# A change to a kernel

A Trainium2 kernel in raw Bass. Each change is traced through the code before it is run; then its result is given, and at the end why.

## The inputs

From the reference program:

~~~python
D_MODEL = 1024
BATCH = 1
SEQ = 1024
DEPTH = 2
N_META = 16
GRID_W = 64
N_MIXERS = 3
RMS_EPS = 1e-6
NA_HEADS = 16
NA_HEAD_DIM = D_MODEL // NA_HEADS
WIN_H = 8
WIN_W = 16
COL_QBLOCK = WIN_W
COL_KBLOCK = 2 * WIN_W
GQA_Q_HEADS = 16
GQA_KV_HEADS = 4
GQA_HEAD_DIM = D_MODEL // GQA_Q_HEADS
Q_BLOCK = 128
ROPE_THETA = 10000.0
ML_HEADS = 4
ML_QK_DIM = D_MODEL // (2 * ML_HEADS)
ML_V_DIM = D_MODEL // ML_HEADS
ML_CHUNK = 64
FFN_RAW = -(-8 * D_MODEL // 3)
FFN_HIDDEN = -(-FFN_RAW // 256) * 256
kernel_name = 'hybrid_natten_gqa_mlstm_encoder'
_drawn_inputs = setup_inputs
def setup_inputs(seed: int = 0) -> dict:
    key = jax.random.key(seed)
    ks = jax.random.split(key, 24)
    f32 = jnp.float32
    n_a = len(range(0, DEPTH, N_MIXERS))
    n_b = len(range(1, DEPTH, N_MIXERS))
    n_c = len(range(2, DEPTH, N_MIXERS))
    def w(k, shape, fan_in):
        return jax.random.normal(k, shape, f32) * (fan_in ** -0.5)
    def gain(k, shape):
        return 1.0 + 0.05 * jax.random.normal(k, shape, f32)
    gqa_cols = (GQA_Q_HEADS + 2 * GQA_KV_HEADS) * GQA_HEAD_DIM
    ml_cols = 2 * ML_HEADS * ML_QK_DIM + 2 * ML_HEADS * ML_V_DIM + 4 * ML_HEADS
    ib = 0.1 * jax.random.normal(ks[15], (n_c, 2, ML_HEADS), f32)
    fb = jnp.linspace(3.0, 6.0, ML_HEADS, dtype=f32) + 0.1 * jax.random.normal(ks[16], (n_c, 2, ML_HEADS), f32)
    c_gate_bias = jnp.stack([ib[:, 0], fb[:, 0], ib[:, 1], fb[:, 1]], axis=1)
    return {
        'x': jax.random.normal(ks[0], (BATCH, SEQ, D_MODEL), f32),
        'meta_tokens': jax.random.normal(ks[1], (N_META, D_MODEL), f32),
        'norm_mix': gain(ks[2], (DEPTH, D_MODEL)),
        'norm_ffn': gain(ks[3], (DEPTH, D_MODEL)),
        'norm_final': gain(ks[4], (D_MODEL,)),
        'a_w_qkv': w(ks[5], (n_a, D_MODEL, 3 * D_MODEL), D_MODEL),
        'a_rel_bias': 0.5 * jax.random.normal(ks[6], (n_a, NA_HEADS, 2 * WIN_H - 1, 2 * WIN_W - 1), f32),
        'a_meta_bias': 0.1 * jax.random.normal(ks[7], (n_a, NA_HEADS, N_META), f32),
        'a_w_o': w(ks[8], (n_a, D_MODEL, D_MODEL), D_MODEL),
        'b_w_qkv': w(ks[9], (n_b, D_MODEL, gqa_cols), D_MODEL),
        'b_q_norm': gain(ks[10], (n_b, GQA_HEAD_DIM)),
        'b_k_norm': gain(ks[11], (n_b, GQA_HEAD_DIM)),
        'b_w_o': w(ks[12], (n_b, D_MODEL, D_MODEL), D_MODEL),
        'c_w_in': w(ks[13], (n_c, D_MODEL, ml_cols), D_MODEL),
        'c_gate_bias': c_gate_bias,
        'c_out_norm': gain(ks[14], (n_c, ML_HEADS * ML_V_DIM)),
        'c_w_o': w(ks[17], (n_c, ML_HEADS * ML_V_DIM, D_MODEL), ML_HEADS * ML_V_DIM),
        'ffn_w1': w(ks[18], (DEPTH, D_MODEL, FFN_HIDDEN), D_MODEL),
        'ffn_w3': w(ks[19], (DEPTH, D_MODEL, FFN_HIDDEN), D_MODEL),
        'ffn_w2': w(ks[20], (DEPTH, FFN_HIDDEN, D_MODEL), FFN_HIDDEN),
    }
def setup_inputs(seed=0):
    import zlib
    import numpy as np
    out = dict(_drawn_inputs(seed))
    spreads = {}
    factors = {'norm_mix': 3.271, 'a_meta_bias': 8.0, 'b_q_norm': 8.0, 'b_k_norm': 8.0}
    for name, (base, spread) in spreads.items():
        noise = np.random.default_rng([zlib.crc32(name.encode()), seed]).standard_normal(out[name].shape)
        drawn = base * np.exp(spread * noise) if base else spread * noise
        out[name] = __import__('jax').numpy.asarray(drawn.astype(out[name].dtype))
    for name, factor in factors.items():
        out[name] = (out[name] * factor).astype(out[name].dtype)
    return out
~~~

## The kernel

This version passes the check below. Parts that the changes do not touch are left out, as marked.

~~~python
from contextlib import ExitStack
import numpy as np
import concourse.bass as bass
from concourse import mybir
from concourse.alu_op_type import AluOpType as ALU
F32 = mybir.dt.float32
F32R = mybir.dt.float32r
BF16 = mybir.dt.bfloat16
ACT = mybir.ActivationFunctionType
AX = mybir.AxisListType
P = 128
D = 1024
KC = D // P
GRID = 1024
META = 16
T = GRID + META
NB = 3
CW = 348
TP = NB * CW
TW = 9 * P
ROWS, COLS = 16, 64
HR = ROWS // 2
CB = 16
NJ = COLS // CB
WIN_R, WIN_C = 8, 16
WC = 32
# ... lines 27 to 29 left out
SN = (WR + 1) * WC
KN = (ROWS + 2) * COLS
HD = 64
# ... lines 33 to 36 left out
HID = 2816
FIT = HID // (2 * P)
EPS = 1e-6
NEG = 1e30
# ... lines 41 to 52 stand in the diff
L_AT = [17, 28, 39, 48, 58]
# ... lines 54 to 60 stand in the diff
    return ap.rearrange("p (b c) -> p b c", b=NB)
def gqa_order():
    order = []
    for g in range(NG + 1):
        new, old = g < NG, g > 0
# ... lines 66 to 72 left out
def build(nc, A, C, out):
    es = ExitStack()
    with es:
        def sem(name):
            return es.enter_context(nc.semaphore(name))
        def sb(name, shape, dt, stack=None):
            return (stack or es).enter_context(nc.sbuf_tensor(name, shape, dt))
        h_spill = nc.dram_tensor("h_spill", (P, KC, TP), F32, kind="Internal").ap()
        o_spill = nc.dram_tensor("o_spill", (P, KC, TP), F32, kind="Internal").ap()
        qkv_spill = nc.dram_tensor("qkv_spill", (NG + 1, P, 3, TP), F32, kind="Internal").ap()
        bias_rows = nc.dram_tensor("bias_rows", (NH, CB, ARR, EW), F32, kind="Internal").ap()
        PS = es.enter_context(nc.psum_tensor("PS", [P, 8, 512], F32))
        D0, D1 = 0, 3
        OB = (5, 3)
        uh = sb("uh", [P, KC, TP], F32R)
        ul = sb("ul", [P, KC, TP], F32R)
# ... lines 89 to 91 left out
        rstd = sb("rstd", [P, TP], F32)
        ssq = sb("ssq", [P, TP], F32)
        ident = sb("ident", [P, P], F32)
        ones = sb("ones", [P, P], F32)
# ... lines 96 to 112 left out
        with ExitStack() as st:
            keys = sb("keys", [P, KN], F32, st)
            vals = sb("vals", [P, TP], F32, st)
            qs = sb("qs", [P, 2, TW], F32R, st)
# ... lines 117 to 130 left out
            mb_raw = sb("mb_raw", [P, NH * META], F32, st)
            otmp = sb("otmp", [64, 512], F32, st)
            ob = sb("ob", [P, TP], F32, st)
            small = sb("small", [P, 3, 4], F32, st)
        with ExitStack() as st:
            cosb = sb("cosb", [P, TP], F32, st)
            sinb = sb("sinb", [P, TP], F32, st)
            selb = sb("selb", [P, 3, P], F32, st)
            bcb = sb("bcb", [P, 3, P], F32, st)
            rotb = sb("rotb", [P, P], F32, st)
            gnb = sb("gnb", [P, 2], F32, st)
            tq = sb("tq", [P, 2, 3, TP], F32, st)
# ... lines 143 to 149 stand in the diff
            ulf = ul[:, :, :].rearrange("p k t -> p (k t)")
            qh = [sb("qh0", [P, QW], F32R, st)[:, :], uhf[:, 0:QW]]
# ... lines 152 to 168 stand in the diff
        s_raw = [sem("raw_slot0_loaded"), sem("raw_slot1_loaded")]
        s_rawk = [sem("raw_slot0_k_loaded"), sem("raw_slot1_k_loaded")]
        s_whi = sem("weight_hi_made")
        s_wrd = sem("weight_ready")
# ... lines 173 to 180 left out
        s_ssq = sem("squares_summed")
        s_st = sem("stat_done")
        s_rt = sem("root_taken")
        s_rs = sem("rstd_ready")
# ... lines 185 to 191 stand in the diff
        s_xra = sem("x_bank6_read")
        s_xrb = sem("x_bank7_read")
        s_pad = sem("pad_zeroed")
        s_silu = sem("silu_made")
# ... lines 196 to 198 left out
        s_hld = sem("h_loaded")
# ... lines 200 to 215 left out
        w_kv = w_qkv_b[:, :, NH * HD:].rearrange("p k (s c) -> p k s c", s=2)
# ... lines 217 to 249 left out
        s_gmem = sem("gqa_float_memory_cleared")
        s_gz = sem("gqa_operands_cleared")
        s_gsq = sem("qk_squared")
# ... lines 253 to 287 stand in the diff
            def fetch(n, slot, src):
                if not (isinstance(n, int) and n < 2):
                    sp.wait_ge(s_wrd, n - 1)
                if len(src.shape) == 4:
                    dst = wraw[:, slot, :].rearrange("p (k s c) -> p k s c", s=2, c=HD)
                    sp.dma_start(dst[:, :, 0, :], src[:, :, 0, :]).then_inc(s_rawk[slot], 16)
                    sp.dma_start(dst[:, :, 1, :], src[:, :, 1, :]).then_inc(s_raw[slot], 16)
                    return
                dst = wraw[:, slot, 0:src.shape[1] * P].rearrange("p (k c) -> p k c", c=P)
                sp.dma_start(dst, src).then_inc(s_raw[slot], 16)
# ... lines 298 to 307 left out
            def fetch_ffn(l):
                fetch_up(U_FF[l], l, 0)
                with sp.Fori(0, FIT - 1) as i:
# ... lines 311 to 313 left out
            def fetch_wo(l, m0=0):
                with sp.Fori(m0, KC) as m:
# ... lines 316 to 324 left out
            sp.dma_start(ident[:, :], C["ident"]).then_inc(s_id, 16)
# ... lines 326 to 328 left out
            sp.dma_start(xt[0:META, 8, :], A["meta_tokens"]).then_inc(s_xl[8], 16)
# ... lines 330 to 370 left out
        def _(po):
# ... lines 372 to 412 left out
            def strips():
                for j in range(NJ):
                    dst = vt[:, 4 * j:4 * j + 4, :].rearrange("p a (b c) -> p (a b) c", c=WC)
                    for b in range(NJ):
                        lo, hi = max(K0[j], CB * b), min(K0[j] + WC, CB * b + CB)
                        if lo < hi:
                            src = vals[:, 256 * b:256 * b + 256].rearrange("p (r c) -> p r c", c=CB)
# ... lines 420 to 422 left out
            def make_strips(p, part, parts):
# ... lines 424 to 430 left out
                for dst, src in jobs[part::parts]:
                    nc.gpsimd.tensor_copy(dst, src).then_inc(s_vs, 1)
            def tile_bias(p, u):
                hd, v = u // 9, u % 9
                if v == 0:
                    po.wait_ge(s_bload[hd], 32 * HR * (p + 1))
                po.wait_ge(s_mbp, p + 1)
                po.wait_ge(s_sb, TILES * p + max(u - 2, 0))
                j, x = v // 2, v % 2
                if v == 8:
                    nc.gpsimd.tensor_tensor(bm[:, u % 3, 0:WC], mbp[:, hd, 0, :], ones[:, 0:WC],
                                            ALU.mult).then_inc(s_bm, 1)
                    return
                o, m_at = (0, WR * WC) if x else (WC, 0)
                nc.gpsimd.tensor_tensor(
# ... lines 446 to 448 left out
                    ALU.subtract).then_inc(s_bm, 1)
                nc.gpsimd.tensor_copy(bm[:, u % 3, m_at:m_at + WC], mbp[:, hd, j % 2, :]).then_inc(s_bm, 1)
            def attend_pair(p, more):
# ... lines 452 to 463 left out
                if more:
                    po.wait_ge(s_bm, 34 * p + 34)
                    split(6 * p + 11, 1, 3 * p + 6)
                    pair_meta_bias(p + 1)
            po.wait_ge(s_mbn, 2)
# ... lines 469 to 471 left out
            with po.Fori(0, NPAIR - 1) as p:
# ... lines 473 to 477 left out
            with po.Fori(0, NG - 1) as g:
                split_pair(6 * g + (U_GQ + 2), 3 * g + (U_GQ // 2 + 1))
                split_pair(6 * g + (U_GQ + 4), 3 * g + (U_GQ // 2 + 2), kv=g)
                split_pair(6 * g + (U_GQ + 6), 3 * g + (U_GQ // 2 + 3))
            split_pair(6 * NG + (U_GQ - 4), 3 * NG + (U_GQ // 2 - 2))
            split_pair(6 * NG + (U_GQ - 2), 3 * NG + (U_GQ // 2 - 1), kv=NG - 1)
# ... lines 484 to 510 stand in the diff
        def _(pe):
            def unit(n, slot, set_, xh, xl, ks_, first, last):
                pe.wait_ge(s_wrd, n + 1)
                for i, k in enumerate(ks_):
                    a, b = wh[:, slot, P * i:P * i + P], wl[:, slot, P * i:P * i + P]
                    for ti, (w, x) in enumerate(((a, xh), (a, xl), (b, xh))):
                        for c in range(NB):
                            mm = nc.tensor.matmul(
# ... lines 519 to 521 left out
                mm.then_inc(s_un, 1)
# ... lines 523 to 527 left out
            def spread(set_, w, x):
                for c in range(NB):
                    mm = nc.tensor.matmul(PS[:, set_ + c, 0:CW], w, x[:, c * CW:(c + 1) * CW],
                                          start=True, stop=True)
                return mm
            def stat(k):
# ... lines 534 to 536 left out
                spread(D1, ones[:, :], ssq[:, :]).then_inc(s_st, 1)
# ... lines 538 to 568 left out
            for i in range(9):
                n = P if i < 8 else META
                pe.wait_ge(s_xl[i], 16)
                for f in range(2):
                    if i:
                        pe.wait_ge(s_xrb if f else s_xra, i)
                    for c in range(4):
                        k = 4 * f + c
                        mm = nc.tensor.transpose(PS[:, 6 + f, c * n:(c + 1) * n],
# ... lines 578 to 583 left out
            def filler(n, c, need):
# ... lines 585 to 590 left out
                for ti, (w, x) in enumerate(((a, uhc), (a, ulc), (b, uhc))):
                    for bk in range(NB):
                        mm = nc.tensor.matmul(PS[:, D0 + bk, 0:CW], w, x[c][:, bk * CW:(bk + 1) * CW],
# ... lines 594 to 597 left out
            def attend_pair(p, more):
                g = 3 * p + G_NA
                dense(6 * p + 4, D0, uhc, ulc, g + 2)
                def scores(u):
                    hd, v = u // 9, u % 9
                    pe.wait_ge(s_sb, TILES * p + max(u - 1, 0))
                    for i, k in enumerate((k3[hd], l3[hd])):
                        if v < 8:
                            j, x = v // 2, v % 2
                            mm = nc.tensor.matmul(PS[:, 6 + u % 2, 0:SN], qs[:, hd, P * v:P * v + P],
                                                  k[:, 5 * x:5 * x + WR + 1, K0[j]:K0[j] + WC],
                                                  start=(i == 0), stop=(i == 1))
                        else:
                            mm = nc.tensor.matmul(PS[:, 6 + u % 2, 0:WC], qs[:, hd, GRID:GRID + P],
                                                  k[:, 0, 0:WC], start=(i == 0), stop=(i == 1))
                    mm.then_inc(s_s, 1)
                def fill(f, tiles):
                    pe.wait_ge(s_tl, FILLS * p + max(f - 1, 0))
                    for c, t in enumerate(tiles):
                        mm = nc.tensor.transpose(PS[:, 3 + f % 2, P * c:P * c + P], t, ident[:, :])
# ... lines 618 to 628 left out
                def pv(i):
# ... lines 630 to 634 left out
                    if v == 4:
                        for i2, t in enumerate((pmh, pml)):
                            mm = nc.tensor.matmul(PS[:, 5, 0:P], vst[:, 16, hd, :], t[:, :],
# ... lines 638 to 642 left out
                    for i2, t in enumerate((pth, ptl)):
                        parts = [(4 * v + 1, 1, 0, 256), (4 * v + 2, 2, 0, 256), (4 * v, 0, 0, 128),
                                 (4 * v + 3, 3, 128, 256), (16 + v % 2, 3, 0, 128), (16 + v % 2, 0, 128, 256)]
                        for i3, (tile, idx, a, b) in enumerate(parts):
                            mm = nc.tensor.matmul(PS[:, 5, o0 + a:o0 + b], vst[:, tile, hd, :],
# ... lines 648 to 682 left out
            for n, (what, g, c) in enumerate(order):
                set_ = D1 if n % 2 else D0
                if what == "w":
                    dense(6 * g + U_GQ + 2 * c, set_, uhc, ulc, G_GQ + n - 1)
                    continue
                pe.wait_ge(s_df, G_GQ + n - 1)
                x = tn[:, g % 2, c, :]
                if what == "sum":
                    pe.wait_ge(s_gsq, 3 * g + 3)
                    for i in range(3):
                        for b in range(NB):
                            mm = nc.tensor.matmul(PS[:, set_ + b, 0:CW], selb[:, i, :],
                                                  tn[:, g % 2, i, b * CW:(b + 1) * CW],
                                                  start=(i == 0), stop=(i == 2))
                    mm.then_inc(s_ga, 1)
# ... lines 698 to 700 left out
                else:
                    pe.wait_ge(s_df, G_GQ + order.index(("spread", g, c)) + 1)
                    spread(set_, rotb[:, :], x).then_inc(s_ga, 1)
            pe.wait_ge(s_gz, CLEARS)
            def tile_max(g, par, b, i):
                t = 4 * b + i
                pe.wait_ge(s_mr, MT * g + t)
                for c, k0 in enumerate((0, CW, T - CW)):
                    mm = nc.tensor.matmul(PS[:, c, 0:CW], qh[par][:, P * t:P * t + P],
# ... lines 710 to 793 stand in the diff
                    attend(2 * i + par, par)
            proj_out(1)
            stat(3)
            ffn(1)
            stat(4)
            for i in range(8):
                pe.wait_ge(s_fs, KC * (i // 4 + 1))
                for f in range(2):
                    if i:
                        pe.wait_ge(s_fcb if f else s_fca, i)
                    for c in range(4):
                        mm = nc.tensor.transpose(PS[:, 6 + f, P * c:P * c + P],
                                                 h[:, 4 * f + c, P * i:P * i + P], ident[:, :])
                    mm.then_inc(s_ft, 1)
        @block.scalar
        def _(act):
            def squares(k, m, buf, sem_, need):
# ... lines 811 to 814 left out
                if k < 4:
                    nc.scalar.activation(uh[:, m, :], h[:, m, :], ACT.Copy,
# ... lines 817 to 820 left out
            def ffn(l):
                gb = G_FF[l]
                def up(g, par):
                    for b in range(2):
# ... lines 825 to 827 left out
                        nc.scalar.activation(gh[:, par, b, :], at[:, b, :], ACT.Copy).then_inc(s_gh, 1)
# ... lines 829 to 837 left out
            def proj_out(l):
                act.wait_ge(s_osp, 16 * (KC + NG * l))
# ... lines 840 to 912 left out
            def attend_pair(p, more):
# ... lines 914 to 924 left out
                def t_hi(u):
                    hd, v = u // 9, u % 9
                    act.wait_ge(s_tf, FILLS * p + (u + 7))
                    bank = 3 + u % 2
# ... lines 929 to 943 left out
                def v_hi(f):
                    act.wait_ge(s_tf, FILLS * p + (f + 1))
                    act.wait_ge(s_pv, 10 * p)
                    nc.scalar.activation(
                        vst[:, 3 * f:3 * f + 3, :, 0:HD],
                        PS[:, 3 + f % 2, 0:3 * P].rearrange("p (t h d) -> p t h d", t=3, h=2),
                        ACT.Copy).then_inc(s_th, 1)
# ... lines 951 to 975 left out
            with act.Fori(0, NPAIR - 1) as p:
# ... lines 977 to 988 left out
            def spill_chunk(g, c, n):
                act.wait_ge(s_rot, n)
                act.dma_start(qkv_spill[g, :, c, :], tq[:, g % 2, c, :]).then_inc(s_qsp[c], 16)
                if g == 0:
                    act.dma_start(qkv_spill[NG, :, c, :], tq[:, 0, c, :]).then_inc(s_qsp[c], 16)
            rots = [(g, c) for what, g, c in order if what == "rot"]
            for n, (what, g, c) in enumerate(order):
# ... lines 996 to 999 left out
                    act.wait_ge(s_df, G_GQ + n + 1)
                    nc.scalar.activation(nwt[:, 0, :], ssq[:, :], ACT.Sqrt).then_inc(s_gsr, 1)
                elif what == "rot":
# ... lines 1003 to 1009 stand in the diff
                                  .rearrange("a p t -> (a p) t")).then_inc(s_qld, 16)
# ... lines 1011 to 1019 stand in the diff
                    act.wait_ge(s_qld, 48 * g + 48)
                    nc.scalar.activation(ks[par][0:64, 0:TP], tkv[0:64, 0:TP], ACT.Copy).then_inc(s_gqh, 1)
                elif n == 1:
                    nc.scalar.activation(kx[par][0:64, 0:T], tkv[0:64, 0:T], ACT.Copy).then_inc(s_gs1, 1)
# ... lines 1024 to 1036 stand in the diff
                                     PS[:, 4, 0:P * n].rearrange("p (t d) -> p t d", t=n)[:, :, HD:P],
                                     ACT.Copy).then_inc(s_vgh, 1)
            def attend(g, par):
                act.wait_ge(s_gql, 5 * g + 5)
# ... lines 1041 to 1090 stand in the diff
                act.wait_ge(s_ft, 2 * i + 1)
                if i >= 2:
                    act.wait_ge(s_out[i % 2], 16 * (i // 2))
                nc.scalar.activation(fin[:, i % 2, 0:512], PS[:, 6, :], ACT.Copy).then_inc(s_fca, 1)
        @block.vector
        def _(dve):
            def add_square(k, m, buf):
                dve.wait_ge(s_sq, KC * k + m + 1)
                if m == 0:
                    ins = nc.vector.tensor_copy(ssq[:, :], buf[:, 0, :])
                else:
                    dve.wait_ge(s_acc, (KC - 1) * k + m)
                    ins = nc.vector.tensor_tensor(ssq[:, :], ssq[:, :], buf[:, m % 2, :], ALU.add)
                ins.then_inc(s_ssq if m == KC - 1 else s_acc, 1)
                if k < 4:
                    dve.wait_ge(s_uh, KC * k + m + 1)
                    nc.vector.scalar_tensor_tensor(ul[:, m, :], h[:, m, :], gains[:, k, m:m + 1],
                                                   uh[:, m, :].bitcast(F32), op0=ALU.mult,
                                                   op1=ALU.subtract).then_inc(s_ur, 1)
            def refine(v, y, t, n):
                nc.vector.reciprocal(y, y).then_inc(s_nw, 1)
                dve.wait_ge(s_nw, 4 * n + 1)
                nc.vector.scalar_tensor_tensor(t, y, -0.5, y, op0=ALU.mult, op1=ALU.mult).then_inc(s_nw, 1)
                dve.wait_ge(s_nw, 4 * n + 2)
                nc.vector.tensor_tensor(t, t, v, ALU.mult).then_inc(s_nw, 1)
                dve.wait_ge(s_nw, 4 * n + 3)
                nc.vector.tensor_scalar(t, t, 1.5, None, ALU.add).then_inc(s_nw, 1)
                dve.wait_ge(s_nw, 4 * n + 4)
                return nc.vector.tensor_tensor(v, y, t, ALU.mult)
            def rsqrt(k, buf):
                dve.wait_ge(s_st, k + 1)
                nc.vector.tensor_scalar(banks(rstd[:, :]), PS[:, D1:D1 + NB, 0:CW], 1.0 / D, EPS,
                                        ALU.mult, ALU.add).then_inc(s_df, 1)
# ... lines 1124 to 1127 left out
            def add_to_h(m, set_, need_sem, need):
                dve.wait_ge(need_sem, need)
                hm = banks(h[:, m, :])
                nc.vector.tensor_tensor(hm, PS[:, set_:set_ + NB, 0:CW], hm, ALU.add).then_inc(s_df, 1)
            def ffn(l):
                ub, gb = U_FF[l], G_FF[l]
                def up(n, g, k, par):
                    for b in range(2):
# ... lines 1136 to 1138 left out
                        nc.vector.tensor_tensor(a3, PS[:, D0:D0 + NB, 0:CW], banks(rstd[:, :]),
                                                ALU.mult).then_inc(s_df, 1)
                        dve.wait_ge(s_silu, k + (b + 1))
                        nc.vector.tensor_tensor(at[:, b, :], at[:, b, :], rstd[:, :], ALU.mult).then_inc(s_sr, 1)
# ... lines 1143 to 1211 left out
            def attend_pair(p, more):
# ... lines 1213 to 1238 left out
                def t_lo(u):
                    hd, v = u // 9, u % 9
                    bank = 3 + u % 2
# ... lines 1242 to 1258 left out
                def v_lo(f):
                    dve.wait_ge(s_th, FILLS * p + (f + 1))
                    nc.vector.tensor_tensor(
                        vst[:, 3 * f:3 * f + 3, :, HD:P],
                        PS[:, 3 + f % 2, 0:3 * P].rearrange("p (t h d) -> p t h d", t=3, h=2),
                        vst[:, 3 * f:3 * f + 3, :, 0:HD].bitcast(F32), ALU.subtract).then_inc(s_tl, 1)
# ... lines 1265 to 1293 left out
            for cls, at_ in ((0, 8), (1, 0)):
                nc.vector.tensor_scalar(mbn[:, :, cls, at_:at_ + META],
                                        mb_raw[:, :].rearrange("p (h m) -> p h m", m=META), -1.0, None,
                                        ALU.mult).then_inc(s_mbn, 1)
# ... lines 1298 to 1307 left out
            nc.vector.tensor_scalar(gnb[:, 0:1], gnb[:, 0:1], HD ** -0.5, None, ALU.mult).then_inc(s_gnb, 1)
            dve.wait_ge(s_gnb, 1)
            for n, (what, g, c) in enumerate(order):
                set_ = D1 if n % 2 else D0
                aux = sum(w != "w" for w, _, _ in order[:n])
                q = slice(0, 64) if c == 2 else slice(0, P)
                raw, t = tq[q, g % 2, c, :], tn[q, g % 2, c, :]
                if what == "w":
# ... lines 1316 to 1318 left out
                    nc.vector.tensor_tensor(banks(tq[:, g % 2, c, :]), PS[:, set_:set_ + NB, 0:CW],
                                            banks(rstd[:, :]), ALU.mult).then_inc(s_df, 1)
                    continue
                dve.wait_ge(s_ga, aux + 1)
                if what == "sum":
                    nc.vector.tensor_scalar(banks(ssq[:, :]), PS[:, set_:set_ + NB, 0:CW], 1.0 / HD, EPS,
                                            ALU.mult, ALU.add).then_inc(s_df, 1)
                    dve.wait_ge(s_gsr, g + 1)
                    refine(ssq[:, :], nwt[:, 0, :], nwt[:, 1, :], 3 + g).then_inc(s_grc, 1)
                elif what == "spread":
                    gain = gnb[q, 1:2] if c == 2 else gnb[q, 0:1]
                    nc.vector.scalar_tensor_tensor(banks(t), banks(raw), gain, PS[q, set_:set_ + NB, 0:CW],
                                                   op0=ALU.mult, op1=ALU.mult).then_inc(s_df, 1)
                    dve.wait_ge(s_df, G_GQ + n + 1)
                    nc.vector.tensor_tensor(raw, t, cosb[q, :], ALU.mult).then_inc(s_cs, 1)
                else:
                    dve.wait_ge(s_cs, sum(w == "spread" for w, _, _ in order[:n]))
                    nc.vector.tensor_tensor(banks(t), PS[q, set_:set_ + NB, 0:CW], banks(sinb[q, :]),
# ... lines 1337 to 1353 stand in the diff
                                        ALU.add).then_inc(s_gz, 1)
            def take_max(g, b, i):
                t = 4 * b + i
                dve.wait_ge(s_mx, MT * g + (t + 1))
# ... lines 1358 to 1366 stand in the diff
                    nc.vector.tensor_tensor(ks[par][64:128, 0:TP], tkv[0:64, 0:TP],
                                            ks[par][0:64, 0:TP].bitcast(F32), ALU.subtract).then_inc(s_gql, 1)
                    return
# ... lines 1370 to 1443 stand in the diff
                for par in range(2):
                    attend(2 * i + par, par)
            proj_out(1)
            ffn(1)
            dve.wait_ge(s_rs, 5)
            for half in (slice(0, GRID // 2), slice(GRID // 2, GRID)):
                for m in range(KC):
                    nc.vector.scalar_tensor_tensor(h[:, m, half], h[:, m, half], gains[:, 4, m:m + 1],
                                                   rstd[:, half], op0=ALU.mult,
                                                   op1=ALU.mult).then_inc(s_fs, 1)
# ... lines 1454 to 1458 left out
def tables():
# ... lines 1460 to 1472 left out
    t = np.arange(GRID)
    row = np.zeros(TP, np.float32)
# ... lines 1475 to 1517 left out
~~~

## The check

Each version is built for the chip and then run in the instruction-level simulator with its race detector on. The run must end, and the outputs must be finite and agree with the reference within bounds. A version can fail by a data race, a semaphore race, a deadlock, NaN or inf, wrong values, a read of memory that it has not written, or a refusal by the build. The simulator fills memory that was never written with NaN and refuses most reads of bytes that still belong to an earlier tile.

## Change 1, to the kernel above

~~~diff
--- before.py
+++ after.py
@@ -41,12 +41,12 @@
 NG = 4
 GH = NH // NG
 QB = 512
-NQB = 9
+NQB = GH * GRID // QB
 KT = 9
 STEPS = NQB * KT
-MT = 33
-QW = GH * GRID + P
-CLEARS = 2 * (6 + -(-QW // (2 * TP))) + 1
+MT = GH * GRID // P
+QW = GH * GRID
+CLEARS = 2 * (4 + -(-QW // (2 * TP))) + 1
 GQ_GROUPS = 10 * NG
 V_AT = [4, 5, 6]
 H_AT = range(10, 60, 5)
@@ -54,7 +54,7 @@
 OR = 5
 M_AT = [0, 2, 4, 6]
 ROW_AT = 8
-PB = 4
+PB = 6
 LAG = 4
 ARR, EW = 23, 48
 def banks(ap):
@@ -143,7 +143,7 @@
             tn = sb("tn", [P, 2, 3, TP], F32, st)
             nwt = sb("nwt", [P, 2, TP], F32, st)
         with ExitStack() as st:
-            ones_r = sb("ones_r", [P, P], F32R, st)
+            ident_r = sb("ident_r", [P, P], F32R, st)
             tqb = sb("tqb", [P, 2, TP], F32, st)
             tkv = sb("tkv", [P, TW], F32, st)
             uhf = uh[:, :, :].rearrange("p k t -> p (k t)")
@@ -152,17 +152,10 @@
             qx = [sb("qx0", [P, QW], F32R, st)[:, :], ulf[:, 0:QW]]
             ks = [sb("ks0", [P, TW], F32R, st)[:, :], uhf[:, QW:QW + TW]]
             kx = [sb("kx0", [P, TW], F32R, st)[:, :], uhf[:, QW + TW:QW + 2 * TW]]
-            vg = [sb("vg0", [P, KT, P], F32R, st)[:, :, :],
-                  ulf[:, QW:QW + KT * P].rearrange("p (t d) -> p t d", d=P)]
+            vg = [sb("vg0", [P, KT, P], F32, st), sb("vg1", [P, KT, P], F32, st)]
             pf = sb("pf", [P, PB, QB], F32, st)
-            ph = sb("ph", [P, PB, QB], F32R, st)
-            pl = sb("pl", [P, PB, QB], F32R, st)
-            acc = sb("acc", [P, 2, QB], F32, st)
-            nmx = sb("nmx", [P, 4], F32, st)
-            dgm = sb("dgm", [P, 4, P], F32R, st)
-            rsm = sb("rsm", [P, 4], F32, st)
-            dgs = sb("dgs", [P, 4, P], F32, st)
-            ot1 = sb("ot1", [64, QB], F32, st)
+            nmx = sb("nmx", [P, 4], F32R, st)
+            rcp = sb("rcp", [64, QB], F32, st)
             ob2 = sb("ob2", [P, 2, TP], F32, st)
         s_id = sem("ident_loaded")
         s_const = sem("gains_loaded")
@@ -185,7 +178,6 @@
         s_nw = sem("refinement_step")
         s_qsp = [sem(f"qkv_chunk{c}_spilled") for c in range(3)]
         s_qld = sem("qkv_loaded")
-        s_vgl = sem("gqa_v_ready")
         s_vt = sem("gqa_v_transposed")
         s_xl = [sem(f"x_tile{i}_loaded") for i in range(9)]
         s_xt = sem("x_transposed")
@@ -253,35 +245,24 @@
         s_gsr = sem("qk_root_taken")
         s_grc = sem("qk_rstd_ready")
         s_ga = sem("aux_product_done")
-        s_vgh = sem("gqa_v_hi_made")
+        s_vgh = sem("gqa_v_by_key")
         s_rot = sem("qk_rotated")
         s_gqh = sem("gqa_hi_made")
         s_gql = sem("gqa_lo_made")
         s_mx = sem("max_scores_done")
         s_mr = sem("max_taken")
-        s_dg = sem("max_diagonal_made")
         s_mrow = sem("max_row_spread")
         s_mset = sem("max_row_set")
         s_sc = sem("gqa_scores_done")
         s_gex = sem("gqa_exp_done")
-        s_gph = sem("gqa_p_hi_made")
-        s_gpl = sem("gqa_p_ready")
-        s_gacc = sem("gqa_p_added")
         s_gpv = sem("gqa_pv_done")
-        s_gsum = sem("gqa_sums_done")
-        s_gdr = sem("sum_diagonal_made")
-        s_gspr = sem("sum_row_spread")
-        s_goa = sem("gqa_o_lo_part_copied")
         s_gob = sem("gqa_o_made")
         s_gc2 = sem("k_gain_loaded")
         s_gs1 = sem("gqa_hi_parts")
-        s_gs2 = sem("gqa_small_parts")
         s_cs = sem("cosine_part_made")
         s_gnb = sem("q_gain_scaled")
-        s_rsm = sem("sums_inverted")
-        s_gds = sem("sum_diagonal_parts")
-        s_got = sem("o_halves_added")
         s_sr = sem("silu_scaled")
+        s_grcp = sem("gqa_sums_inverted")
         block = es.enter_context(nc.Block())
         @block.sync
         def _(sp):
@@ -484,27 +465,13 @@
             split_pair(U_WO[1], U_WO[1] // 2)
             for spilled in s_qsp:
                 po.wait_ge(spilled, 16 * NG + 16)
-            for t in (tkv[:, :], ob2[:, :, :]):
+            for t in (tkv[:, :], ob2[:, :, :], vg[0][:, KT - 1, HD:P], vg[1][:, KT - 1, HD:P]):
                 nc.gpsimd.memset(t, 0.0).then_inc(s_gmem, 1)
-            def attend(g):
-                for s in range(STEPS):
-                    b, kt = divmod(s, KT)
-                    n = QB if b < 8 else P
-                    if kt == 0:
-                        continue
-                    po.wait_ge(s_gex, STEPS * g + (s + 1))
-                    cur = pf[:, s % PB, 0:n]
-                    if kt == 1:
-                        po.wait_ge(s_gsum, NQB * g + max(b - 1, 0))
-                        ins = nc.gpsimd.tensor_tensor(acc[:, b % 2, 0:n], pf[:, (s - 1) % PB, 0:n], cur, ALU.add)
-                    else:
-                        po.wait_ge(s_gacc, 8 * NQB * g + (8 * b + kt - 1))
-                        q = slice(0, META) if kt == KT - 1 else slice(0, P)
-                        ins = nc.gpsimd.tensor_tensor(acc[q, b % 2, 0:n], acc[q, b % 2, 0:n],
-                                                      pf[q, s % PB, 0:n], ALU.add)
-                    ins.then_inc(s_gacc, 1)
-            with po.Fori(0, NG) as g:
-                attend(g)
+            for t in vg:
+                nc.gpsimd.memset(t[:, 0:KT - 1, HD:P], 1.0).then_inc(s_gmem, 1)
+            po.wait_ge(s_gmem, 6)
+            for t in vg:
+                nc.gpsimd.memset(t[0:META, KT - 1, HD:P], 1.0).then_inc(s_gmem, 1)
             split_wo(1)
             split_ffn(1)
         @block.tensor
@@ -710,84 +677,56 @@
                                           ks[par][:, k0:k0 + CW], start=True, stop=True)
                 mm.then_inc(s_mx, 1)
             def max_row(g, b):
-                nt = 4 if b < 8 else 1
-                pe.wait_ge(s_dg, MT * g + (4 * b + nt))
-                for i in range(nt):
-                    mm = nc.tensor.matmul(PS[:, 4, P * i:P * i + P], ones_r[:, :], dgm[:, i, :],
-                                          start=True, stop=True)
+                pe.wait_ge(s_mr, MT * g + (4 * b + 4))
+                for i in range(4):
+                    mm = nc.tensor.matmul(PS[:, 4, P * i:P * i + P], nmx[:, i:i + 1].to_broadcast([P, P]),
+                                          ident_r[:, :], start=True, stop=True)
                 mm.then_inc(s_mrow, 1)
             def v_by_key(g, f):
                 pe.wait_ge(s_qld, 48 * g + 48)
                 if f or not isinstance(g, int):
-                    pe.wait_ge(s_vgl, 3 * g + f)
+                    pe.wait_ge(s_vgh, 3 * g + f)
                 for i, t in enumerate(range(4 * f, min(4 * f + 4, KT))):
                     mm = nc.tensor.transpose(PS[:, 4, P * i:P * i + P], tkv[:, P * t:P * t + P], ident[:, :])
                 mm.then_inc(s_vt, 1)
             def attend(g, par):
-                def cols(b):
-                    return slice(QB * b, QB * b + (QB if b < 8 else P))
-                def sums(b):
-                    nt = 4 if b < 8 else 1
-                    pe.wait_ge(s_gacc, 8 * NQB * g + 8 * (b + 1))
-                    pe.wait_ge(s_mset, NQB * g + (b + 2))
-                    if b + 1 in V_AT:
-                        pe.wait_ge(s_vgl, 3 * g + (4 + V_AT.index(b + 1)))
-                    for i in range(nt):
-                        mm = nc.tensor.matmul(PS[:, 4, i:i + 1], acc[:, b % 2, P * i:P * i + P], ones[:, 0:1],
-                                              start=True, stop=True)
-                    mm.then_inc(s_gsum, 1)
-                def sums_row(b):
-                    nt = 4 if b < 8 else 1
-                    pe.wait_ge(s_gdr, NQB * g + (b + 1))
-                    for i in range(nt):
-                        mm = nc.tensor.matmul(PS[:, 4, P * i:P * i + P], ones[:, :], dgs[:, i, :],
-                                              start=True, stop=True)
-                    mm.then_inc(s_gspr, 1)
-                pe.wait_ge(s_vgl, 3 * g + 3)
+                pe.wait_ge(s_vgh, 3 * g + 3)
                 for s in range(STEPS + LAG):
                     b, kt = divmod(s, KT)
                     if s < STEPS:
                         pe.wait_ge(s_gex, STEPS * g + max(s - 1, 0))
-                        n = QB if b < 8 else P
                         for i, (k, q) in enumerate(((ks[par], qh[par]), (kx[par], qx[par]))):
                             if kt == 0 and i:
                                 pe.wait_ge(s_mset, NQB * g + (b + 1))
-                            mm = nc.tensor.matmul(PS[:, 6 + s % 2, 0:n], k[:, P * kt:P * kt + P], q[:, cols(b)],
-                                                  start=(i == 0), stop=(i == 1))
+                            mm = nc.tensor.matmul(PS[:, 6 + s % 2, :], k[:, P * kt:P * kt + P],
+                                                  q[:, QB * b:QB * b + QB], start=(i == 0), stop=(i == 1))
                         mm.then_inc(s_sc, 1)
                         if kt == 0 and b in V_AT:
                             v_by_key(g + 1, V_AT.index(b))
-                        nb = (g, par, b + 1) if b < 8 else (g + 1, 1 - par, 0)
-                        if kt == 0 and b == 8:
+                        nb = (g, par, b + 1) if b < NQB - 1 else (g + 1, 1 - par, 0)
+                        if kt == 0 and b == NQB - 1:
                             pe.wait_ge(s_gql, 5 * g + 10)
                             pe.wait_ge(s_gqh, 5 * g + 10)
-                        if kt in M_AT and not (b == 7 and kt):
+                        if kt in M_AT:
                             tile_max(*nb, M_AT.index(kt))
                         if kt == ROW_AT:
-                            pe.wait_ge(s_gob, NQB * g + b)
+                            if b in V_AT:
+                                pe.wait_ge(s_vgh, 3 * g + (4 + V_AT.index(b)))
                             max_row(nb[0], nb[2])
                     if s >= LAG:
                         b2, kt2 = divmod(s - LAG, KT)
-                        n = QB if b2 < 8 else P
-                        pe.wait_ge(s_gpl, STEPS * g + (s - LAG + 1))
+                        pe.wait_ge(s_gex, STEPS * g + (s - LAG + 1))
                         if kt2 == 0:
                             pe.wait_ge(s_gob, NQB * g + max(b2 - 1, 0))
-                        for i, t in enumerate((ph, pl)):
-                            mm = nc.tensor.matmul(PS[:, OB[b2 % 2], 0:n], vg[par][:, kt2, :], t[:, (s - LAG) % PB, 0:n],
-                                                  start=(kt2 == 0 and i == 0), stop=(kt2 == 8 and i == 1))
-                        mm.then_inc(s_gpv, 1)
-                        if kt2 == 8:
-                            sums(b2)
-                        if b2 and kt2 == 0:
-                            sums_row(b2 - 1)
-                sums_row(NQB - 1)
+                        nc.tensor.matmul(PS[:, OB[b2 % 2], :], vg[par][:, kt2, :], pf[:, (s - LAG) % PB, :],
+                                         start=(kt2 == 0), stop=(kt2 == KT - 1)).then_inc(s_gpv, 1)
             for f in range(3):
                 v_by_key(0, f)
             pe.wait_ge(s_gql, 5)
             pe.wait_ge(s_gqh, 5)
             for i in range(4):
                 tile_max(0, 0, 0, i)
-            pe.wait_ge(s_vgl, 3)
+            pe.wait_ge(s_vgh, 3)
             max_row(0, 0)
             with pe.Fori(0, NG // 2) as i:
                 for par in range(2):
@@ -1003,7 +942,7 @@
                     spill_chunk(g, c, rots.index((g, c)) + 1)
             for spilled in s_qsp:
                 act.wait_ge(spilled, 16 * NG + 16)
-            act.wait_ge(s_gmem, 2)
+            act.wait_ge(s_gmem, 8)
             def load(g):
                 for c in range(2):
                     act.dma_start(tqb[:, c, :], qkv_spill[bass.ds(g, 1), :, c, :]
@@ -1011,9 +950,8 @@
                 act.dma_start(tkv[:, 0:TP], qkv_spill[bass.ds(g, 1), :, 2, :]
                               .rearrange("a p t -> (a p) t")).then_inc(s_qld, 16)
             def set_max(g, par, b):
-                n = QB if b < 8 else P
                 act.wait_ge(s_mrow, NQB * g + (b + 1))
-                nc.scalar.activation(qx[par][64:65, QB * b:QB * b + n], PS[64:65, 4, 0:n],
+                nc.scalar.activation(qx[par][64:65, QB * b:QB * b + QB], PS[64:65, 4, :],
                                      ACT.Copy).then_inc(s_mset, 1)
             def hi_part(g, par, n):
                 if n == 0:
@@ -1024,13 +962,10 @@
                 else:
                     hh, half = divmod(n - 2, 2)
                     c, e = divmod(hh, 2)
-                    src = tqb[64 * e:64 * e + 64, c, :]
                     q = slice(64 * half, 64 * half + 64)
-                    m0 = GH * GRID + META * hh
-                    nc.scalar.activation(qh[par][q, m0:m0 + META], src[:, GRID:T], ACT.Copy).then_inc(s_gs1, 1)
-                    nc.scalar.activation(qh[par][q, GRID * hh:GRID * hh + GRID], src[:, 0:GRID],
+                    nc.scalar.activation(qh[par][q, GRID * hh:GRID * hh + GRID], tqb[64 * e:64 * e + 64, c, 0:GRID],
                                          ACT.Copy).then_inc(s_gs1 if half == 0 else s_gqh, 1)
-            def v_hi(g, par, f):
+            def v_copy(g, par, f):
                 act.wait_ge(s_vt, 3 * g + f + 1)
                 n = min(4, KT - 4 * f)
                 nc.scalar.activation(vg[par][:, 4 * f:4 * f + n, 0:HD],
@@ -1041,50 +976,29 @@
                 act.wait_ge(s_gqh, 5 * g + 5)
                 act.wait_ge(s_vt, 3 * g + 3)
                 load(g + 1)
-                def p_hi(s):
-                    n = QB if s < 8 * KT else P
-                    act.wait_ge(s_gex, STEPS * g + (s + 1))
-                    if s >= PB:
-                        act.wait_ge(s_gpv, STEPS * g + (s - PB + 1))
-                    nc.scalar.activation(ph[:, s % PB, 0:n], pf[:, s % PB, 0:n], ACT.Copy).then_inc(s_gph, 1)
                 for s in range(STEPS):
                     b, kt = divmod(s, KT)
-                    n = QB if b < 8 else P
                     act.wait_ge(s_sc, STEPS * g + (s + 1))
-                    if s >= PB:
-                        b3, k3_ = divmod(s - PB, KT)
-                        act.wait_ge(s_gpl, STEPS * g + (s - PB + 1))
-                        act.wait_ge(s_gacc, 8 * NQB * g + (8 * b3 + max(k3_, 1)))
+                    act.wait_ge(s_gpv, STEPS * g + (s - PB + 1) if s >= PB else STEPS * g)
                     q = slice(0, META) if kt == KT - 1 else slice(0, P)
-                    nc.scalar.activation(pf[q, s % PB, 0:n], PS[q, 6 + s % 2, 0:n], ACT.Exp).then_inc(s_gex, 1)
+                    nc.scalar.activation(pf[q, s % PB, :], PS[q, 6 + s % 2, :], ACT.Exp).then_inc(s_gex, 1)
                     if kt == ROW_AT:
-                        set_max(*((g, par, b + 1) if b < 8 else (g + 1, 1 - par, 0)))
-                    if s:
-                        p_hi(s - 1)
-                    if b and kt == LAG + 1:
-                        act.wait_ge(s_gpv, STEPS * g + KT * b)
-                        act.wait_ge(s_gob, NQB * g + (b - 1))
-                        nc.scalar.activation(ot1[:, :], PS[64:128, OB[(b - 1) % 2], :], ACT.Copy).then_inc(s_goa, 1)
+                        set_max(*((g, par, b + 1) if b < NQB - 1 else (g + 1, 1 - par, 0)))
                     if s in H_AT:
-                        if s == H_AT[0]:
-                            act.wait_ge(s_gpv, STEPS * g)
                         hi_part(g + 1, 1 - par, H_AT.index(s))
                     if kt == 1 and b in V_AT:
-                        v_hi(g + 1, 1 - par, V_AT.index(b))
-                p_hi(STEPS - 1)
-                act.wait_ge(s_gpv, STEPS * g + STEPS)
-                act.wait_ge(s_gob, NQB * g + 8)
-                nc.scalar.activation(ot1[:, 0:P], PS[64:128, OB[0], 0:P], ACT.Copy).then_inc(s_goa, 1)
+                        v_copy(g + 1, 1 - par, V_AT.index(b))
             load(0)
             act.wait_ge(s_gz, CLEARS)
             for n in range(10):
                 hi_part(0, 0, n)
             for f in range(3):
-                v_hi(0, 0, f)
+                v_copy(0, 0, f)
             set_max(0, 0, 0)
             with act.Fori(0, NG // 2) as i:
                 for par in range(2):
                     attend(2 * i + par, par)
+            act.wait_ge(s_mset, NQB * NG + 1)
             proj_out(1)
             ffn(1)
             for i in range(8):
@@ -1337,17 +1251,15 @@
                                             ALU.mult).then_inc(s_df, 1)
                     dve.wait_ge(s_df, G_GQ + n + 1)
                     nc.vector.tensor_tensor(raw, raw, t, ALU.add).then_inc(s_rot, 1)
-            dve.wait_ge(s_gmem, 2)
+            dve.wait_ge(s_gmem, 8)
             zero = ob2[:, :, :].rearrange("p a t -> p (a t)")
-            m0 = GH * GRID + GH * META
             for par in range(2):
-                clear = [qh[par][:, m0:QW], qx[par][0:64, m0:QW], ks[par][:, TP:TW], kx[par][0:64, T:TW],
-                         kx[par][64:P, :]]
+                clear = [ks[par][:, TP:TW], kx[par][0:64, T:TW], kx[par][64:P, :]]
                 clear += [qx[par][64:P, a:min(a + 2 * TP, QW)] for a in range(0, QW, 2 * TP)]
                 for t in clear:
                     base = 0 if t.shape[0] == P or t.shape[1] < TP and t.shape[0] == 64 else 64
                     nc.vector.tensor_copy(t, zero[base:base + t.shape[0], 0:t.shape[1]]).then_inc(s_gz, 1)
-            nc.vector.tensor_copy(ones_r[:, :], ones[:, :]).then_inc(s_gz, 1)
+            nc.vector.tensor_copy(ident_r[:, :], ident[:, :]).then_inc(s_gz, 1)
             dve.wait_ge(s_gz, CLEARS - 2)
             for par in range(2):
                 nc.vector.tensor_scalar(kx[par][64:65, 0:T], zero[64:65, 0:T], 1.0, None,
@@ -1358,9 +1270,6 @@
                 dve.wait_ge(s_mrow, NQB * g + b)
                 nc.vector.tensor_reduce(nmx[:, i:i + 1], PS[:, 0:3, 0:CW], AX.XY, ALU.max,
                                         negate=True).then_inc(s_mr, 1)
-                dve.wait_ge(s_mr, MT * g + (t + 1))
-                nc.vector.tensor_scalar(dgm[:, i, :], ident[:, :], nmx[:, i:i + 1], None,
-                                        ALU.mult).then_inc(s_dg, 1)
             def lo_part(g, par, n):
                 dve.wait_ge(s_gqh, 5 * g + (n + 1))
                 if n == 0:
@@ -1370,74 +1279,33 @@
                 hh = n - 1
                 c, e = divmod(hh, 2)
                 r = slice(64 * e, 64 * e + 64)
-                m0 = GH * GRID + META * hh
-                nc.vector.tensor_tensor(qx[par][0:64, m0:m0 + META], tqb[r, c, GRID:T],
-                                        qh[par][r, m0:m0 + META].bitcast(F32), ALU.subtract).then_inc(s_gs2, 1)
                 nc.vector.tensor_tensor(qx[par][0:64, GRID * hh:GRID * hh + GRID], tqb[r, c, 0:GRID],
                                         qh[par][r, GRID * hh:GRID * hh + GRID].bitcast(F32),
                                         ALU.subtract).then_inc(s_gql, 1)
-            def v_lo(g, par, f):
-                dve.wait_ge(s_vgh, 3 * g + f + 1)
-                n = min(4, KT - 4 * f)
-                nc.vector.tensor_tensor(vg[par][:, 4 * f:4 * f + n, HD:P],
-                                        PS[:, 4, 0:P * n].rearrange("p (t d) -> p t d", t=n)[:, :, HD:P],
-                                        vg[par][:, 4 * f:4 * f + n, 0:HD].bitcast(F32),
-                                        ALU.subtract).then_inc(s_vgl, 1)
             def attend(g, par):
-                def divide(b):
-                    nt = 4 if b < 8 else 1
-                    dve.wait_ge(s_gsum, NQB * g + (b + 1))
-                    nc.vector.reciprocal(rsm[:, 0:nt], PS[:, 4, 0:nt]).then_inc(s_rsm, 1)
-                    dve.wait_ge(s_rsm, NQB * g + (b + 1))
-                    for i in range(nt):
-                        nc.vector.tensor_scalar(dgs[:, i, :], ident[:, :], rsm[:, i:i + 1], None,
-                                                ALU.mult).then_inc(s_gdr if i == nt - 1 else s_gds, 1)
                 def o_block(b):
-                    n = QB if b < 8 else P
-                    dve.wait_ge(s_goa, NQB * g + (b + 1))
-                    dve.wait_ge(s_gspr, NQB * g + (b + 1))
-                    nc.vector.tensor_tensor(ot1[:, 0:n], PS[0:64, OB[b % 2], 0:n], ot1[:, 0:n], ALU.add).then_inc(s_got, 1)
-                    dve.wait_ge(s_got, NQB * g + (b + 1))
+                    dve.wait_ge(s_gpv, STEPS * g + KT * (b + 1))
                     dve.wait_ge(s_osp, 16 * g + 16 * KC)
-                    if b < 8:
-                        hh, half = divmod(b, 2)
-                        c, e = divmod(hh, 2)
-                        nc.vector.tensor_tensor(ob2[64 * e:64 * e + 64, c, QB * half:QB * half + QB],
-                                                ot1[:, :], PS[0:64, 4, :], ALU.mult).then_inc(s_gob, 1)
-                        return
-                    for hh in range(GH):
-                        c, e = divmod(hh, 2)
-                        m = slice(META * hh, META * hh + META)
-                        nc.vector.tensor_tensor(ob2[64 * e:64 * e + 64, c, GRID:T], ot1[:, m],
-                                                PS[0:64, 4, m], ALU.mult).then_inc(s_gob if hh == 3 else s_gs2, 1)
-                def p_lo(s):
-                    n = QB if s < 8 * KT else P
-                    dve.wait_ge(s_gph, STEPS * g + (s + 1))
-                    nc.vector.tensor_tensor(pl[:, s % PB, 0:n], pf[:, s % PB, 0:n], ph[:, s % PB, 0:n].bitcast(F32),
-                                            ALU.subtract).then_inc(s_gpl, 1)
+                    bank = OB[b % 2]
+                    nc.vector.reciprocal(rcp[:, :], PS[64:128, bank, :]).then_inc(s_grcp, 1)
+                    dve.wait_ge(s_grcp, NQB * g + (b + 1))
+                    hh, half = divmod(b, 2)
+                    c, e = divmod(hh, 2)
+                    nc.vector.tensor_tensor(ob2[64 * e:64 * e + 64, c, QB * half:QB * half + QB],
+                                            PS[0:64, bank, :], rcp[:, :], ALU.mult).then_inc(s_gob, 1)
                 for s in range(STEPS):
                     b, kt = divmod(s, KT)
-                    if kt in M_AT and not (b == 7 and kt):
-                        take_max(*((g, b + 1) if b < 8 else (g + 1, 0)), M_AT.index(kt))
-                    if s:
-                        p_lo(s - 1)
-                    if kt == 2 and b in V_AT:
-                        v_lo(g + 1, 1 - par, V_AT.index(b))
+                    if kt in M_AT:
+                        take_max(*((g, b + 1) if b < NQB - 1 else (g + 1, 0)), M_AT.index(kt))
                     if s in L_AT:
                         if s == L_AT[0]:
                             dve.wait_ge(s_gpv, STEPS * g)
                         lo_part(g + 1, 1 - par, L_AT.index(s))
-                    if b and kt == LAG - 1:
-                        divide(b - 1)
-                    if b and kt == LAG + 1:
+                    if b and kt == LAG:
                         o_block(b - 1)
-                p_lo(STEPS - 1)
-                divide(8)
-                o_block(8)
+                o_block(NQB - 1)
             for n in range(5):
                 lo_part(0, 0, n)
-            for f in range(3):
-                v_lo(0, 0, f)
             for i in range(4):
                 take_max(0, 0, i)
             with dve.Fori(0, NG // 2) as i:
~~~

### Trace

1. The hunks in order.
 - Constants: `NQB` = 4*1024/512 = 8, `MT` = 32, `QW` = 4096, `STEPS` = 72, `CLEARS` = 13, `PB` = 6.
 - Tiles: `ident_r` for `ones_r`; `vg` becomes two F32 tiles; `ph`, `pl`, `acc`, `dgm`, `rsm`, `dgs`, `ot1` go; `nmx` becomes F32R; `rcp` is new.
 - Semaphores: the split, sum and diagonal ones go; `s_grcp` is new.
 - Pool engine: its `attend` goes; memsets of `vg` come in, `s_gmem` to 8.
 - PE: `max_row` by broadcast, bank 4; sums taken out of PV, banks 5 and 3; waits on `s_vgh`.
 - Scalar: `p_hi` and `ot1` copies go; `v_hi` becomes `v_copy`; a final `s_mset` wait.
 - Vector: clears, `take_max`, `lo_part` and `o_block` are cut down.

2. Constants and clears. Does `CLEARS` match? Per `par` the list has three entries plus `range(0, 4096, 2088)`, two entries: 5. Two pars give 10, `ident_r` makes 11, and the two `kx[par][64:65, 0:T]` writes make 13 = 2*(4+2)+1. `dve.wait_ge(s_gz, CLEARS - 2)` waits 11. The base rule: `qx` pieces have 64 rows and 2088 or 2008 columns, so base 64; `kx[0:64, T:TW]` has 112 columns, base 0. Counts agree. The `uhf` views end at 4096+2304 = 6400 of 8352. Space shrinks.

3. What does dropping the meta queries do? `ob2[.., GRID:T]` is no longer written by `o_block`, but `memset` of all of `ob2` left zeros there, so its spill holds finite values. The layer is the last of two, and the final transposes read `h` only for `i in range(8)`, columns 0 to 1023. Meta query rows feed no output; meta keys are still used as tile 8.

4. Pool memsets. The first loop gives four increments, the 1.0 loop two: `po.wait_ge(s_gmem, 6)` covers both zero writes of tile `KT - 1` before rows 0:16 get 1.0. Then 8; Scalar and Vector wait for 8. Could the memset hit bytes still used by the previous stage? Before it stand the waits for 80 on each `s_qsp`: five spills per chunk. Each spill follows `s_rot`, the end of the Vector chain through `tn`, `rotb`, `cosb`, `nwt` and `selb`. Ordered. PE reads of the ones come after `s_gz` 13, itself after `s_gmem` 8.

5. The sums. PV uses stationary `vg[par][:, kt2, :]`: columns 0:64 are V, 64:128 ones. By the Trainium skill's TensorE page the result is `lhsT.T @ rhs`, so PSUM rows 0 to 63 hold V'p and rows 64 to 127 the sum of p. For tile 8 exp writes only rows 0:16 of `pf`; rows 16 to 127 are old. Was the slot ever written? s = 8 uses slot 2, filled in full at s = 2; s = 17 uses slot 5, filled at s = 5. Finite. The ones of rows 16 to 127 are zero, and V there is the transpose of `tkv`'s zeroed or padded columns. Those pads decide only V's part, from the same `tkv` as before. Both operands are F32, as in `spread`.

6. `pf` slots. Exp s waits `s_gpv` 72g+s-5, that is PV s-6, the slot's last reader. PE issues PV s-6 in its step s-2, which needs exps up to s-4 and, at kt 0, also the `set_max` that Scalar issues after exp s-3. For s < 6 it waits 72g, all of the previous group. PE's trailing steps 72 to 75 need no exp of the next group. No cycle. That wait also stands in for the removed `H_AT[0]` wait, which guarded `qh[1-par]` and `vg[1-par]`.

7. `max_row`. `nmx[:, i:i+1].to_broadcast([P, P])` times `ident_r` gives out[m, n] = nmx[n]: the row in every partition, as the old ones-times-diagonal product. F32R rounding enters as before through `dgm`, and one shift for all keys cancels in the softmax. PE waits `s_mr` 32g+4b+4, all four tiles. `take_max(b)` waits `s_mrow` 8g+b, so row b-1 has read `nmx`. `ident_r` is covered by `s_gz`. Is a zero-step stationary operand legal? The skill's SBUF page gives operands step/count pairs with partitions from dim 0, and here dim 0 steps a row. It does not say that F32R stationary data needs a nonzero step; nor does the skill speak of a max reduce into F32R. Both remain small build risks.

8. Bank 4. Row b is read by `set_max(b)`; the scores of block b at kt 0 wait `s_mset` 8g+b+1 before anything else writes the bank. For b = 4, `v_by_key(g+1, 0)` follows that wait, Scalar copies at kt 1 (`s_vgh` 3g+4), and `max_row` at kt 8 waits 3g+4. b = 6 gives 3g+6. At start, PE waits `s_vgh` 3 before row 0, and f = 1 waits 1. Closed by those lines.

9. Maxima over group borders. At b = 7, `nb` is block 0 of g+1; PE first waits `s_gql` and `s_gqh` 5g+10. The parts are made at s = 10 to 55 and 17 to 58, before s = 63. Four tiles follow at kt 0, 2, 4, 6 and `take_max(g+1, 0, i)` at the same steps: t = 32(g+1)+i on both. Row 8(g+1)+1 then feeds `set_max`. `s_gqh` still rises 5 per group, since half 1 carries it. Consistent.

10. Output banks. Block b uses `OB[b % 2]`. `o_block(b-1)` runs at kt 4 of block b and waits `s_gpv` 72g+9b; PE issues that PV at its step 9b+3. PE's PV at kt2 0 waits `s_gob` 8g+max(b2-1, 0): for b2 = 2 it is `o_block(0)`; for b2 = 0 and 1, all of the previous group. Vector reads bank 5 while PE writes bank 3. No collision, and `o_block(7)` needs only PE's trailing PVs, so no cycle.

11. `o_block`'s operands. `reciprocal` reads PSUM rows 64:128 into `rcp` at partition 0; the old `lo_part` shifts partitions likewise. The product waits `s_grcp` 8g+b+1, so the read after write has its semaphore, as the skill's VectorE page demands. It has one PSUM and one SBUF input, so the two-PSUM-input rule is met. The next `reciprocal` rewrites `rcp` behind a chain of waits: `take_max` instructions come between, PE's `max_row` waits for their `s_mr`, and the next `o_block` waits `s_gpv` for a PV that PE issues after that. Between `o_block(7)` and the next group's `o_block(0)` several maxima also run. Closed.

12. The removed Pool `attend`. Pool now reaches `split_wo(1)` early. Its slot waits are left out; `wh` and `wl` are not operands of the attention. The SP lines that spill `ob2` are left out too. `s_osp` 16g+128 in `o_block` orders the overwriting of `ob2`.

13. The tail. PE's `proj_out(1)` uses banks 3 to 5 again. Scalar waits `s_mset` 33 = 1 + 4*8, so the bank 4 read is done; `s_osp` at 16*(KC+NG) covers the last outputs. Bank 0 to 2 reads precede `o_block(7)` on Vector.

14. Weighing. No printed line breaks an order, a count or a value. The riskiest new access is PV's read of stale `pf` rows under tile 8, closed by the zeros in `vg[..][:, KT - 1, HD:P]` and the full writes of slots in steps 0 to 5. What remains is builder acceptance of the broadcast F32R stationary operand and F32R reduce, and unseen slot waits. The forecast is a pass.

Verdict before the run: it passes the check (chance of passing: 82 in 100).

### Result

The version passed the check. It also gave the right result on a Trainium2 chip.

## Why change 1 passed

A near version failed with a data race:

~~~text
RaceCondition: Single-core race (core 0)
WRITE(h) without proper synchronization with prior op WRITE(qx0) which is Activation instruction #1096, but this WRITE is only synchronized with Activation instructions through #1095. The current op is SDMA packets on HWDGE queue of Activation (qActDynamicHW) engines 0,1,2,3,4,5,6,7,8,9,10,11,12,13,14,15 (#106 on engine 0).
Prior Instruction I-11026 : ACT Activation wait:S[max_row_spread]>=R[Activation_tmp_11023] out=[dt.float32r@qx0_set+262144:[[4096, 1], [1, 512]]] in=[dt.float32@PS_set+264192:[[4096, 1], [1, 512]], 0, 1, 0] func=ActivationFunctionType.Copy  update:S[max_row_set]++1
[cut]
~~~

From that version to this one:

~~~diff
--- before.py
+++ after.py
@@ -999,4 +999,5 @@
                 for par in range(2):
                     attend(2 * i + par, par)
+            act.wait_ge(s_mset, NQB * NG + 1)
             proj_out(1)
             ffn(1)
~~~

The easiest place to break was the end of the Scalar loop. In group 3, block 7, `set_max(*((g, par, b + 1) if b < NQB - 1 else (g + 1, 1 - par, 0)))` becomes `set_max(4, 0, 0)`: a write of `qx[0][64:65, 0:512]` for a group that never runs. No scores follow, so PE's wait on `s_mset` never covers it.

The old kernel did: PE's `sums(8)` waited for `s_mset` at 9g+10 before the sums that the last outputs needed. This change deletes `sums`, and adds `act.wait_ge(s_mset, NQB * NG + 1)` before `proj_out(1)`. The count is 1 + 4*8 = 33, exactly that last write.

The near version differs by that line alone. Its message names an Activation Copy from `PS` to `qx0` that waits on `max_row_spread` and updates `max_row_set`, against a write of `h` by a DMA on the Activation queue. It was synchronized only through instruction #1095, likely the last exp, which is ordered through PV and the outputs. The overlap of `h` with `qx0` comes from the message; the load stands in left-out lines.

The rule is from the Trainium skill's PSUM page: the sequencer waits for prior engine instructions to be dispatched, not to complete. Sharing a queue therefore does not order the DMA.

The trace in hindsight. The forecast was right. Step 13 quoted the deciding wait and its count, 33, but credited it with "the bank 4 read is done". What it protects is the write of `qx0` against the load of `h`, which no step named. Step 14 put the main risk in stale `pf` rows instead; steps 5 and 6 close that one properly.

No printed number proved false. "PE's proj_out(1) uses banks 3 to 5 again" in step 13 rests on left-out lines, as do the Pool slot waits of step 12 and the spill of `ob2`.

The result settles step 7's doubts: the build takes the broadcast F32R stationary operand and the F32R max reduce, and the chip run gave the right result with them.

To carry over. When a change deletes a block of waits, check the look-ahead work that a loop's last trip does for a next trip that never comes: find what now waits for its completion before a DMA from the same engine's queue reuses the memory.
